# A change to a kernel

A Trainium2 kernel in Tile for eight cores. Each change is traced through the code before it is run; then its result is given, and at the end why.

## The inputs

From the reference program:

~~~python
D_MODEL = 1024
BATCH = 1
SEQ = 512
DEPTH = 1
CHUNK = 64
GMLP_BLOCK = 128
GMLP_GROUPS = 8
GMLP_WIDTH = D_MODEL
GMLP_GROUP_WIDTH = GMLP_WIDTH // GMLP_GROUPS
HEAD_DIM = 64
N_HEADS = D_MODEL // HEAD_DIM
N_KV_HEADS = 4
WINDOW = 128
WINDOW_CHUNKS = WINDOW // CHUNK
ATTN_WIDTH = N_HEADS * HEAD_DIM
KV_WIDTH = N_KV_HEADS * HEAD_DIM
IN_SPLITS = (GMLP_WIDTH, GMLP_WIDTH, ATTN_WIDTH, KV_WIDTH, KV_WIDTH, D_MODEL, D_MODEL)
IN_WIDTH = sum(IN_SPLITS)
N_GROUPS = 4
EXPERTS_PER_GROUP = 8
N_EXPERTS = N_GROUPS * EXPERTS_PER_GROUP
TOP_K = 2
D_EXPERT = D_MODEL // 2
EPS = 1e-6
NEG_INF = -1e30
kernel_name = "hybrid_gmlp_swa_hmoe_block"
_drawn_inputs = setup_float32
def setup_float32(seed: int = 0) -> dict:
    key = jax.random.key(0)
    ks = jax.random.split(key, 24)
    f32 = jnp.float32
    L = DEPTH
    def nrm(k, shape, scale):
        return jax.random.normal(k, shape, f32) * scale
    return {
        "x": nrm(ks[0], (BATCH, SEQ, D_MODEL), 1.0),
        "norm_mix_g": 1.0 + nrm(ks[1], (L, D_MODEL), 0.02),
        "w_in": nrm(ks[2], (L, D_MODEL, IN_WIDTH), D_MODEL ** -0.5),
        "gate_bias": nrm(ks[3], (L, 2 * D_MODEL), 0.1),
        "gmlp_ln_g": 1.0 + nrm(ks[4], (L, GMLP_WIDTH), 0.02),
        "gmlp_ln_b": nrm(ks[5], (L, GMLP_WIDTH), 0.02),
        "gmlp_w_s": nrm(ks[6], (L, GMLP_GROUPS, GMLP_BLOCK, GMLP_BLOCK), 0.5 * GMLP_BLOCK ** -0.5),
        "gmlp_b_s": 1.0 + nrm(ks[7], (L, GMLP_GROUPS, GMLP_BLOCK), 0.1),
        "attn_sinks": nrm(ks[8], (L, N_HEADS), 0.5),
        "w_branch_a": nrm(ks[9], (L, GMLP_WIDTH, D_MODEL), GMLP_WIDTH ** -0.5),
        "w_branch_b": nrm(ks[10], (L, ATTN_WIDTH, D_MODEL), ATTN_WIDTH ** -0.5),
        "w_out": nrm(ks[11], (L, D_MODEL, D_MODEL), D_MODEL ** -0.5),
        "norm_ffn_g": 1.0 + nrm(ks[12], (L, D_MODEL), 0.02),
        "w_router_group": nrm(ks[13], (L, D_MODEL, N_GROUPS), D_MODEL ** -0.5),
        "b_router_group": nrm(ks[14], (L, N_GROUPS), 0.01),
        "w_router_expert": nrm(ks[15], (L, D_MODEL, N_EXPERTS), D_MODEL ** -0.5),
        "b_router_expert": nrm(ks[16], (L, N_EXPERTS), 0.01),
        "w_gate": nrm(ks[17], (L, N_EXPERTS, D_MODEL, D_EXPERT), D_MODEL ** -0.5),
        "w_up": nrm(ks[18], (L, N_EXPERTS, D_MODEL, D_EXPERT), D_MODEL ** -0.5),
        "w_down": nrm(ks[19], (L, N_EXPERTS, D_EXPERT, D_MODEL), D_EXPERT ** -0.5),
        "norm_final_g": 1.0 + nrm(ks[20], (D_MODEL,), 0.02),
    }
def setup_float32(seed=0):
    import zlib
    import numpy as np
    out = dict(_drawn_inputs(seed))
    spreads = {}
    factors = {'gmlp_ln_g': 3.913,
     'gmlp_ln_b': 4.912,
     'attn_sinks': 3.509,
     'b_router_group': 4.166,
     'b_router_expert': 3.314,
     'norm_final_g': 2.95}
    for name, (base, spread) in spreads.items():
        noise = np.random.default_rng([zlib.crc32(name.encode()), seed]).standard_normal(out[name].shape)
        drawn = base * np.exp(spread * noise) if base else spread * noise
        out[name] = __import__('jax').numpy.asarray(drawn.astype(out[name].dtype))
    for name, factor in factors.items():
        out[name] = (out[name] * factor).astype(out[name].dtype)
    return out
def setup_inputs():
    return {k: jnp.asarray(v).astype(jnp.bfloat16) for k, v in setup_float32(0).items()}
~~~

## The kernel

This version passes the check below.

~~~python
import numpy as np
import ml_dtypes
from concourse import mybir
import concourse.bass as bass
BF = mybir.dt.bfloat16
F32 = mybir.dt.float32
ACT = mybir.ActivationFunctionType
OP = mybir.AluOpType
AX = mybir.AxisListType
EPS = 1e-6
NEG = -1e30
CAP = 64
def input_shard_spec():
    E = ("core_a", "core_b", "hbm")
    C = ("core_a", "core_b")
    return {
        "gmlp_ln_g": (None, C),
        "gmlp_ln_b": (None, C),
        "gmlp_w_s": (None, C, None, None),
        "gmlp_b_s": (None, C, None),
        "attn_sinks": (None, C),
        "w_branch_a": (None, None, C),
        "w_branch_b": (None, None, C),
        "w_gate": (None, E, None, None),
        "w_up": (None, E, None, None),
        "w_down": (None, E, None, None),
    }
def _const_bf():
    p = np.arange(128)
    ident = np.eye(128)
    ltri = ((p[:, None] % 64) < (p[None, :] % 64)) * 1.0
    comb = ((p[:, None] % 64) == (p[None, :] % 64)) * 1.0
    ones = np.ones((128, 128))
    iota = np.broadcast_to(np.arange(1, CAP + 1), (128, CAP))
    return np.concatenate([ident, ltri, comb, ones, iota], 1).astype(ml_dtypes.bfloat16)
def _dist():
    i = np.arange(128)[:, None]
    j = np.arange(192)[None, :]
    dist = np.abs(i + 64 - j).astype(np.float32)
    valid = np.where(i < 64, j < 128, j >= 64)
    d = np.where(valid, dist, 1e32)
    def perm(t, h):
        return np.concatenate([t[:, 64:], t[:, :64]][::1 - 2 * h], 1)
    return np.stack([perm(d, h) for h in range(2)], 1).astype(ml_dtypes.bfloat16)
def _first():
    return np.stack([np.full((1, 64), NEG), np.zeros((1, 64))]).astype(ml_dtypes.bfloat16)
def _slopes():
    return -np.power(2.0, -8.0 * (np.arange(16) + 1) / 16).astype(np.float32).reshape(4, 4)
WINDOWS = {"start": 2, "a": 2, "b": 3, "m": 4, "c": 99}
def kernel(tc, ins, outs):
    nc = tc.nc
    G = [list(range(8))]
    cbf_d = nc.inline_tensor(_const_bf(), name="const_bf")
    dist_d = nc.inline_tensor(_dist(), name="dist_tab")
    first_d = nc.inline_tensor(_first(), name="first_tab")
    slope_d = nc.inline_tensor(_slopes(), name="slope_tab")
    V, S, P, T = nc.vector, nc.scalar, nc.gpsimd, nc.tensor
    dma = nc.sync.dma_start
    pid = nc.sync.partition_id()
    bit = nc.sync.snap(pid % 2)
    cg = nc.sync.snap(pid // 2)
    w_in = ins["w_in"]
    DEP = mybir.DependencyInfo(mybir.DependencyClass.Sync, mybir.DependencyReason.DATA)
    ORD = mybir.DependencyInfo(mybir.DependencyClass.NoSync, mybir.DependencyReason.DATA)
    with tc.sbuf_pool(name="sb", bufs=1) as sb, tc.psum_pool(name="ps", bufs=8) as psp:
        def tl(name, shape, dt=BF, tag=None, bufs=None):
            kw = {}
            if tag:
                kw["tag"] = tag
            if bufs:
                kw["bufs"] = bufs
            return sb.tile(shape, dt, name=name, **kw)
        def bank(name, shape=(128, 512), dt=F32):
            return psp.tile(list(shape), dt, name=name, tag="bank")
        with tc.high_priority():
            pidv = nc.vector.partition_id()
            bitv = nc.vector.snap(pidv % 2)
            offv = [nc.vector.snap((1 - bitv) * 128), nc.vector.snap(bitv * 256)]
            pidt = nc.tensor.partition_id()
            offt = [nc.tensor.snap((1 - pidt % 2) * 128), nc.tensor.snap((pidt % 2) * 256)]
        st_all = tl("st_all", [128, 8, 12], F32)
        a_all = tl("a_all", [128, 8, 256])
        b_all = tl("b_all", [128, 8, 256])
        m_all = tl("m_all", [128, 8, 64])
        hn_all = tl("hn_all", [128, 8, 512])
        c_all = tl("c_all", [128, 8, 4], F32)
        y_all = [a_all, b_all]
        ho = hn_all[:].rearrange("p (j r) (u f) -> p j r u f", j=2, u=2)
        o_all = [ho[:, j].rearrange("p r u f -> p (r u) f") for j in range(2)]
        shared = dict(st=st_all, a=a_all, b=b_all, m=m_all, hn=hn_all, c=c_all,
                      y0=y_all[0], y1=y_all[1], o0=o_all[0], o1=o_all[1])
        bufs = [st_all, a_all, b_all, m_all, hn_all, c_all]
        wz = tl("wz", [128, 512])
        V.memset(wz[:], 0.0)
        wj = tl("wj", [128, 8], F32)
        warm = bank("warm")
        wd = tl("wd", [128, 2])
        for i in range(2):
            V.tensor_copy(wd[:, i:i + 1], wz[:, bass.ds(offv[i], 1)])
            T.matmul(warm[:, 0:128], wz[:, 0:128], wz[:, bass.ds(offt[i], 128)], start=True, stop=True)
        V.tensor_copy(wd[:, 0:1], wz[:, bass.ds(bitv, 1)])
        def warm_pe(n):
            for _ in range(n):
                T.matmul(warm[:], wz[:, 0:128], wz[:], start=True, stop=True)
        x_sb = tl("x_sb", [128, 3, 1024], tag="t8a")
        xw = ins["x"][0]
        adma = nc.scalar.dma_start
        cbf = tl("cbf", [128, 512 + CAP])
        dd = tl("dd", [128, 2, 192])
        sm = tl("sm", [8, 128])
        sm2 = tl("sm2", [8, 128])
        adma(out=cbf[:], in_=cbf_d[:, :])
        adma(out=dd[:], in_=dist_d[:, :, :])
        adma(out=sm[:], in_=ins["norm_mix_g"][0].rearrange("(k p) -> k p", p=128))
        S.activation(wj[:], wz[:, 0:8], ACT.Gelu)
        for b in range(2):
            dma(out=x_sb[:, 1 + b, :], in_=xw[bass.ds(bit * 256 + b * 128, 128), :])
        ident = cbf[:, 0:128]
        ltri = cbf[:, 128:256]
        comb = cbf[:, 256:384]
        ones = cbf[:, 384:512]
        iota = cbf[:, 512:512 + CAP]
        def wcols(t, off, n):
            return dma(out=t, in_=w_in[0, :, bass.ds(off, n)].rearrange("(k p) n -> p k n", p=128))
        wv = tl("wv", [128, 8, 320], tag="t5")
        wqu = tl("wqu", [128, 2, 8, 256], tag="t8d")
        wq, wu = wqu[:, 0], wqu[:, 1]
        wk = tl("wk", [128, 8, 128])
        wgg = tl("wgg", [128, 2, 8, 256], tag="t8e")
        wcols(wv[:, :, 0:256], cg * 256 + 1024, 256)
        dma(out=x_sb[:, 0, :], in_=xw[bass.ds((2 - bit) * 128, 128), :])
        wcols(wk[:, :, 0:64], cg * 64 + 3072, 64)
        wcols(wq, cg * 256 + 2048, 256)
        wcols(wu, cg * 256, 256)
        fm = tl("fm", [1, 64])
        dma(out=fm[:], in_=first_d[bass.ds(bit, 1)].rearrange("o p j -> (o p) j"))
        sk = tl("sk", [128, 4])
        dma(out=sk[:], in_=ins["attn_sinks"][0].partition_broadcast(128))
        nsl = tl("nsl", [128, 4], F32)
        dma(out=nsl[:], in_=slope_d[bass.ds(cg, 1)].rearrange("o h -> (o h)").partition_broadcast(128))
        wcols(wv[:, :, 256:320], cg * 64 + 3328, 64)
        ws = tl("ws", [128, 2, 128])
        dma(out=ws[:], in_=ins["gmlp_w_s"][0].rearrange("g i j -> i g j"))
        bs = tl("bs", [128, 2, 128])
        dma(out=bs[:], in_=ins["gmlp_b_s"][0].partition_broadcast(128))
        gbv = ins["gate_bias"][0].rearrange("(r p) -> r p", p=128)
        dma(out=sm2[0:2, :], in_=gbv[bass.ds(cg * 2, 2), :])
        dma(out=sm2[2:4, :], in_=gbv[bass.ds(cg * 2 + 8, 2), :])
        dma(out=sm2[4:6, :], in_=ins["gmlp_ln_g"][0].rearrange("(r p) -> r p", p=128))
        dma(out=sm2[6:8, :], in_=ins["gmlp_ln_b"][0].rearrange("(r p) -> r p", p=128))
        wcols(wgg[:, 0], cg * 256 + 3584, 256)
        wcols(wgg[:, 1], cg * 256 + 4608, 256)
        wa = tl("wa", [128, 8, 256])
        wb = tl("wb", [128, 8, 256])
        dma(out=wa[:], in_=ins["w_branch_a"][0].rearrange("(k p) n -> p k n", p=128))
        lastw = dma(out=wb[:], in_=ins["w_branch_b"][0].rearrange("(k p) n -> p k n", p=128))
        wo = tl("wo", [128, 8, 1024], tag="t16")
        wor = ins["w_out"][0].rearrange("(k p) n -> p k n", p=128)
        pieces = [(wo[:, 2 * i:2 * i + 2, :], wor[:, 2 * i:2 * i + 2, :]) for i in range(4)]
        wge, wue = [], []
        for e in range(4):
            for nm, lst in (("w_gate", wge), ("w_up", wue)):
                t = tl(f"{nm}{e}", [128, 8, 512])
                src = ins[nm][0, e].rearrange("(k p) n -> p k n", p=128)
                pieces += [(t[:, 4 * i:4 * i + 4, :], src[:, 4 * i:4 * i + 4, :]) for i in range(2)]
                lst.append(t)
        state = {"next": 0, "last": lastw}
        def release(point, after=None):
            n = WINDOWS[point]
            for i in range(n):
                if state["next"] >= len(pieces):
                    return
                dst, src = pieces[state["next"]]
                state["next"] += 1
                d = dma(out=dst, in_=src)
                tc.add_manual_dep(d.ins, state["last"].ins.name, ORD, reason="weights in order")
                if i == 0 and after is not None:
                    tc.add_manual_dep(d.ins, after.ins.name, DEP, reason="keep the queues free for an exchange")
                state["last"] = d
        release("start")
        xo = tl("xo", [128, 512])
        gf = tl("gf", [128, 512])
        gl = tl("gl", [128, 512])
        def half(t, hf):
            return t.rearrange("(j u f) -> u j f", j=2, u=2)[hf]
        for hf in range(2):
            hp_ = slice(hf * 64, hf * 64 + 64)
            for j in range(2):
                c0 = j * 512 + hf * 256
                dma(out=xo[hp_, j * 256:j * 256 + 256], in_=xw.rearrange("(p r) d -> r p d", r=8)[bass.ds(pid, 1), :, c0:c0 + 256].rearrange("o p d -> (o p) d"))
            dma(out=gf[hp_, :].rearrange("p (j f) -> p j f", j=2), in_=half(ins["norm_ffn_g"][0], hf).partition_broadcast(64))
            dma(out=gl[hp_, :].rearrange("p (j f) -> p j f", j=2), in_=half(ins["norm_final_g"], hf).partition_broadcast(64))
        wr = tl("wr", [128, 2, 4, 36])
        wrg = tl("wrg", [128, 2, 16])
        wre = tl("wre", [128, 2, 128])
        for a in range(2):
            for t, nm in ((wrg, "w_router_group"), (wre, "w_router_expert")):
                dma(out=t[a * 64:a * 64 + 64], in_=ins[nm][0, a * 512:a * 512 + 512].rearrange("(h p j) n -> p h (j n)", h=2, j=4))
        P.tensor_copy(wr[:, :, :, 0:4], wrg[:].rearrange("p h (j n) -> p h j n", j=4))
        P.tensor_copy(wr[:, :, :, 4:36], wre[:].rearrange("p h (j n) -> p h j n", j=4))
        br = tl("br", [128, 36])
        dma(out=br[:, 0:4], in_=ins["b_router_group"][0].partition_broadcast(128))
        dma(out=br[:, 4:36], in_=ins["b_router_expert"][0].partition_broadcast(128))
        def add_down():
            wd01 = tl("wd01", [128, 2, 4, 1024], tag="t16")
            wd2 = tl("wd2", [128, 4, 1024], tag="t8a")
            wd3 = tl("wd3", [128, 4, 1024], tag="t8e")
            wde = [wd01[:, 0], wd01[:, 1], wd2[:], wd3[:]]
            for j in range(2):
                for e in (2, 3, 0, 1):
                    src = ins["w_down"][0, e].rearrange("(k p) n -> p k n", p=128)
                    pieces.append((wde[e][:, :, j * 512:j * 512 + 512], src[:, :, j * 512:j * 512 + 512]))
            return wde
        nh = tl("nh", [128, 4], F32)
        P.memset(nh[:], -0.5)
        def rsqrt(out, in_, scale, n=1):
            t = tl(out.name + "_t", [128, n], F32)
            V.tensor_scalar(t[:], in_, scale, EPS, OP.mult, OP.add)
            P.tensor_tensor(out[:], t[:], nh[:, 0:n], OP.pow)
        ms = tc.manual_schedule(engines={mybir.EngineType.PE, mybir.EngineType.Activation, mybir.EngineType.DVE, mybir.EngineType.Pool})
        with ms, tc.collective(replica_groups=G, shared_outs=[t[:] for t in bufs], sems=len(shared)) as cc:
            sems = dict(zip(shared, cc.sems))
            def bcast(key, src, **kw):
                inc = cc.remote_dma_broadcast_einops(shared[key][:], src, remote_sem=sems[key], **kw)
                cc.wait_inc(sems[key], inc, acquire=[shared[key][:]])
                return cc.last_trigger
            A2A = dict(rearrange="R p S f -> S p R f")
            AG = dict(repeat="R p f -> S p R f")
            smt_ps = bank("smt_ps", [128, 8], BF)
            T.transpose(smt_ps[:], sm[:], ident[0:8, 0:8])
            gmix = tl("gmix", [128, 8], F32)
            V.tensor_copy(gmix[:], smt_ps[:])
            combf = tl("combf", [128, 128], F32)
            P.tensor_copy(combf[:], comb)
            ss = tl("ss", [128, 3], F32)
            rx = [tl(f"rx{b}", [128, 1], F32) for b in range(3)]
            drh = tl("drh", [128, 3, 128])
            drl = tl("drl", [128, 3, 128])
            xT = tl("xT", [128, 8, 384])
            def warm_on(t, n):
                f = t[:]
                while len(f.shape) > 2:
                    f = f.rearrange("p a b -> p (a b)") if len(f.shape) == 3 else f.rearrange("p a b c -> p (a b c)")
                for _ in range(n):
                    T.matmul(warm[:], wz[:, 0:128], f, start=True, stop=True)
            def transpose_in(b):
                sq = tl(f"sq{b}", [128, 1024], tag="sq", bufs=1)
                S.activation(sq[:], x_sb[:, b, :], ACT.Square, accum_out=ss[:, b:b + 1])
                tp = bank(f"xt_ps{b}", [128, 8, 128], BF)
                for k in range(8):
                    T.transpose(tp[:, k, :], x_sb[:, b, k * 128:(k + 1) * 128], ident)
                return tp
            def transpose_out(b, tp):
                V.tensor_tensor(xT[:, :, b * 128:(b + 1) * 128], tp[:],
                                gmix[:].unsqueeze(2).to_broadcast([128, 8, 128]), OP.mult)
            def diag_r(b):
                V.tensor_scalar(drh[:, b, :], ident, rx[b][:], None, OP.mult)
                V.scalar_tensor_tensor(drl[:, b, :], ident, rx[b][:], drh[:, b, :], OP.mult, OP.subtract)
            warm_pe(4)
            tps = [transpose_in(b) for b in (1, 2)]
            transpose_out(1, tps[0])
            rsqrt(rx[1], ss[:, 1:2], 1.0 / 1024)
            transpose_out(2, tps[1])
            rsqrt(rx[2], ss[:, 2:3], 1.0 / 1024)
            v_sb = tl("v_sb", [128, 2, 256])
            va_sb = tl("va_sb", [128, 3, 64])
            st = tl("st", [128, 12], F32)
            vps = []
            for b in range(2):
                vp = bank(f"v_ps{b}", [128, 256])
                vps.append(vp)
                for k in range(8):
                    T.matmul(vp[:], xT[:, k, (b + 1) * 128:(b + 2) * 128], wv[:, k, 0:256], start=(k == 0), stop=(k == 7))
            tp0 = transpose_in(0)
            for b in range(2):
                S.activation(v_sb[:, b, :], vps[b][:], ACT.Gelu, scale=rx[b + 1][:])
            V.tensor_copy(wk[:, :, 64:128], wk[:, :, 0:64])
            diag_r(1)
            rsqrt(rx[0], ss[:, 0:1], 1.0 / 1024)
            diag_r(2)
            for b in range(2):
                V.bn_stats(st[:, b * 6:b * 6 + 6], v_sb[:, b, :])
            bcast("st", st[:], **AG)
            transpose_out(0, tp0)
            diag_r(0)
            def proj(w, name, rhs):
                pp = bank(name, [128, 2, 256])
                for c in range(2):
                    for k in range(8):
                        T.matmul(pp[:, c, :], w[:, k, c * 128:(c + 1) * 128], rhs(k), start=(k == 0), stop=(k == 7))
                return pp
            kT = tl("kT", [128, 320])
            qT = tl("qT", [128, 2, 256])
            uT = tl("uT", [128, 2, 256])
            qp = proj(wq, "q_ps", lambda k: xT[:, k, 128:384])
            rb_ps = bank("rb_ps", [128, 384])
            T.matmul(rb_ps[:], ones, drh[:].rearrange("p b t -> p (b t)"), start=True, stop=False)
            T.matmul(rb_ps[:], ones, drl[:].rearrange("p b t -> p (b t)"), start=False, stop=True)
            rB = tl("rB", [128, 384], F32)
            S.copy(rB[:], rb_ps[:])
            rB2 = rB[:, 128:384].unsqueeze(1).to_broadcast([128, 2, 256])
            nsink = tl("nsink", [128, 8], F32)
            V.tensor_scalar(nsink[:].rearrange("p (h b) -> p h b", h=4), sk[:].unsqueeze(2).to_broadcast([128, 4, 2]), -1.0, None, OP.mult)
            tbb = tl("tbb", [128, 2, 4, 192], tag="t6")
            tbh, tbl = tbb[:, 0], tbb[:, 1]
            for n in range(2):
                V.tensor_scalar(tbh[:, n], dd[:, n % 2], nsl[:, n:n + 1], None, OP.mult)
                V.scalar_tensor_tensor(tbl[:, n], dd[:, n % 2], nsl[:, n:n + 1], tbh[:, n], OP.mult, OP.subtract)
            for n in range(2, 4):
                tf = tl(f"tf{n}", [128, 192], F32, tag="tf", bufs=1)
                P.tensor_scalar(tf[:], dd[:, n % 2], nsl[:, n:n + 1], None, OP.mult)
                P.tensor_copy(tbh[:, n], tf[:])
                P.tensor_tensor(tbl[:, n], tf[:], tbh[:, n], OP.subtract)
            kp = bank("k_ps", [128, 320])
            for k in range(8):
                T.matmul(kp[:], wk[:, k, :], xT[:, k, 64:384], start=(k == 0), stop=(k == 7))
            vap = bank("va_ps", [128, 3, 64])
            for b in range(3):
                for k in range(8):
                    T.matmul(vap[:, b, :], xT[:, k, b * 128:(b + 1) * 128], wv[:, k, 256:320], start=(k == 0), stop=(k == 7))
            smt2_ps = bank("smt2_ps", [128, 8], BF)
            T.transpose(smt2_ps[:], sm2[:], ident[0:8, 0:8])
            wsT_ps = bank("wsT_ps", [128, 2, 128], BF)
            for g in range(2):
                T.transpose(wsT_ps[:, g, :], ws[:, g, :], ident)
            up = proj(wu, "u_ps", lambda k: xT[:, k, 128:384])
            V.scalar_tensor_tensor(qT[:], qp[:], 0.125, rB2, OP.mult, OP.mult)
            V.tensor_tensor(kT[:], kp[:], rB[:, 64:384], OP.mult)
            for b in range(3):
                V.tensor_scalar(va_sb[:, b, :], vap[:, b, :], rx[b][:], None, OP.mult)
            smt = tl("smt", [128, 8], F32)
            V.tensor_copy(smt[:], smt2_ps[:])
            gbh = tl("gbh", [128, 4], F32)
            V.tensor_scalar(gbh[:], smt[:, 0:4], 0.5, None, OP.mult)
            wsT = tl("wsT", [128, 2, 128])
            V.tensor_copy(wsT[:], wsT_ps[:])
            V.memset(wsT[64:128, :, 0:64], 0.0)
            va2_ps = bank("va2_ps", [64, 2, 64])
            T.matmul(va2_ps[:], ident[64:128, 64:128], va_sb[64:128, 0:2, :], start=True, stop=True)
            va2 = tl("va2", [64, 2, 64])
            rs_ps = bank("rs_ps", [128, 2, 128])
            T.matmul(rs_ps[:], ones, wsT[:], start=True, stop=True)
            stx = tl("stx", [128, 4, 12], F32)
            V.tensor_copy(stx[:], st_all[:].rearrange("p (c s) f -> p s c f", s=2)[:, bass.ds(bitv, 1)].rearrange("p o c f -> p (o c) f"))
            mv = tl("mv", [128, 2, 2], F32)
            for b in range(2):
                V.bn_aggr(mv[:, b, :], stx[:, :, b * 6:b * 6 + 6])
            rv = tl("rv", [128, 2], F32)
            rsqrt(rv, mv[:, :, 1], 1.0, 2)
            uf = tl("uf", [128, 2, 256], F32, tag="t2", bufs=2)
            V.tensor_tensor(uf[:], up[:], rB2, OP.mult)
            S.activation(uT[:], uf[:], ACT.Gelu)
            vn = tl("vn", [128, 2, 256])
            for b in range(2):
                V.tensor_scalar(vn[:, b, :], v_sb[:, b, :], mv[:, b, 0:1], rv[:, b:b + 1], OP.subtract, OP.mult)
            V.tensor_copy(va2[:], va2_ps[:])
            ebias = tl("ebias", [128, 2, 128], F32)
            for g in range(2):
                V.scalar_tensor_tensor(ebias[:, g, :], rs_ps[:, g, :], smt[:, 6 + g:7 + g], bs[:, g, :], OP.mult, OP.add)
            sp = [[None, None], [None, None]]
            pr = tl("pr", [128, 2, 2, 384])
            mx = tl("mx", [128, 8], F32)
            nmx = tl("nmx", [128, 8], F32)
            es = tl("es", [128, 8], F32)
            den = tl("den", [128, 8], F32)
            rden = tl("rden", [128, 8], F32)
            def scores(c):
                for h in range(2):
                    s_ = bank(f"s_ps{c}{h}", [128, 2, 192])
                    sp[c][h] = s_
                    for t in (tbh, tbl):
                        T.matmul(s_[:], ident, t[:, 2 * c + h].unsqueeze(1).to_broadcast([128, 2, 192]), start=(t is tbh), stop=False)
                    f0 = 128 if h == 0 else 0
                    T.matmul(s_[:, 0, f0:f0 + 64], ones[0:1, :], fm[:], start=False, stop=False)
                for b in range(2):
                    for part in range(2):
                        for h in range(2):
                            hs = slice(h * 64, h * 64 + 64)
                            m0, p0 = (0, 128) if h == 0 else (64, 0)
                            q_ = qT[hs, c, b * 128:(b + 1) * 128]
                            if part == 0:
                                T.matmul(sp[c][h][:, b, m0:m0 + 128], q_, kT[hs, b * 128 + 64:b * 128 + 192], start=False, stop=False)
                            else:
                                T.matmul(sp[c][h][:, b, p0:p0 + 64], q_, kT[hs, b * 128:b * 128 + 64], start=False, stop=(b == 1))
            def row_max(c):
                for h in range(2):
                    n = c * 4 + h * 2
                    V.tensor_reduce(mx[:, n:n + 2], sp[c][h][:], AX.X, OP.max)
                    V.scalar_tensor_tensor(nmx[:, n:n + 2], mx[:, n:n + 2], -1.0, nsink[:, n:n + 2], OP.mult, OP.min)
                V.tensor_tensor(es[:, c * 4:c * 4 + 4], nmx[:, c * 4:c * 4 + 4], nsink[:, c * 4:c * 4 + 4], OP.subtract)
            def exps(c):
                n = c * 4
                for h in range(2):
                    for b in range(2):
                        i = n + h * 2 + b
                        S.activation(pr[:, c, b, h * 192:h * 192 + 192], sp[c][h][:, b, :], ACT.Exp,
                                     bias=nmx[:, i:i + 1], accum_out=den[:, i:i + 1])
                S.activation(es[:, n:n + 4], es[:, n:n + 4], ACT.Exp)
            def normalize(c):
                n = c * 4
                V.tensor_tensor(den[:, n:n + 4], den[:, n:n + 4], es[:, n:n + 4], OP.add)
                V.reciprocal(rden[:, n:n + 4], den[:, n:n + 4])
                for b in range(2):
                    for h in range(2):
                        i = n + h * 2 + b
                        pv = pr[:, c, b, h * 192:h * 192 + 192]
                        V.tensor_scalar(pv, pv, rden[:, i:i + 1], None, OP.mult)
            att = [bank("att_ps0", [128, 256]), None]
            pts = {}
            def values_t(c):
                for b in range(2):
                    ptp = bank(f"pt_ps{c}{b}", [128, 3, 128], BF)
                    for i in range(3):
                        T.transpose(ptp[:, i, :], pr[:, c, b, i * 128:(i + 1) * 128], ident)
                    pt = tl(f"pt{c}{b}", [128, 3, 128], tag="pt", bufs=4)
                    (V.tensor_copy if b == 0 else S.copy)(pt[:], ptp[:])
                    pts[c, b] = pt
            def values(c):
                for b in range(2):
                    for h in range(2):
                        o = att[c][h * 64:h * 64 + 64, b * 128:(b + 1) * 128]
                        T.matmul(o, va_sb[:, b + 1, :], pts[c, b][:, 2 * h, :], start=True, stop=False)
                        lp_ = va2[:, b, :] if h == 0 else va_sb[64:128, b, :]
                        T.matmul(o, lp_, pts[c, b][h * 64:h * 64 + 64, 1, :], start=False, stop=True)
            scores(0)
            sv = bank("sv_ps", [128, 2, 2, 128])
            for b in range(2):
                for g in range(2):
                    T.matmul(sv[:, g, b, :], vn[:, b, g * 128:(g + 1) * 128], wsT[:, g, :], start=True, stop=True)
            scores(1)
            row_max(0)
            exps(0)
            svs = tl("svs", [128, 2, 2, 128], F32, tag="t2", bufs=2)
            a_src = tl("a_src", [128, 4, 2, 2, 128], tag="t5")
            for g in range(2):
                V.scalar_tensor_tensor(svs[:, g], sv[:, g], smt[:, 4 + g:5 + g],
                                       ebias[:, g, :].unsqueeze(1).to_broadcast([128, 2, 128]), OP.mult, OP.add)
            row_max(1)
            exps(1)
            normalize(0)
            tg = [tl(f"tg{i}", [128, 2, 256], F32) for i in range(2)]
            gps = [None, None]
            def gate(i, c):
                if c == 0:
                    gps[i] = bank(f"g_ps{i}", [128, 2, 256])
                for b in range(2):
                    for k in range(8):
                        T.matmul(gps[i][:, c, b * 128:(b + 1) * 128], wgg[:, i, k, c * 128:(c + 1) * 128],
                                 xT[:, k, bass.ds(offt[b], 128)], start=(k == 0), stop=(k == 7))
            def gate_act(i):
                V.tensor_tensor(tg[i][:], gps[i][:], rBG[:].rearrange("p b t -> p (b t)").unsqueeze(1).to_broadcast([128, 2, 256]), OP.mult)
                for c in range(2):
                    S.activation(tg[i][:, c], tg[i][:, c], ACT.Tanh, bias=gbh[:, 2 * i + c:2 * i + c + 1], scale=0.5)
            rBG = tl("rBG", [128, 2, 128], F32)
            gate(0, 0)
            gate(0, 1)
            values_t(0)
            V.tensor_tensor(a_src[:, 0].rearrange("p b g t -> p g b t"), svs[:],
                            uT[:].rearrange("p g (b t) -> p g b t", b=2), OP.mult)
            fa = a_src[:].rearrange("p q s c t -> p q (s c t)")
            V.tensor_copy(fa[:, 1:3], fa[:, 0:1].to_broadcast([128, 2, 512]))
            si = V.tensor_copy(fa[:, 3], fa[:, 0])
            def flat(src):
                return src[:].rearrange("p q s c t -> p (q s) (c t)")
            bcast("a", flat(a_src), **A2A)
            release("a", after=si)
            gate(1, 0)
            values(0)
            normalize(1)
            att_src = tl("att_src", [128, 4, 2, 2, 128], tag="t8a")
            def att_out(c):
                ap = att[c][:].rearrange("p (b t) -> p b t", b=2)
                V.tensor_copy(att_src[:, 0, :, c], ap)
                S.copy(att_src[:, 1, :, c], ap)
                si = V.tensor_copy(att_src[:, 2, :, c], att_src[:, 0, :, c])
                S.copy(att_src[:, 3, :, c], att_src[:, 1, :, c])
                return si
            values_t(1)
            att_out(0)
            att[1] = bank("att_ps1", [128, 256])
            gate(1, 1)
            values(1)
            si = att_out(1)
            bcast("b", flat(att_src), **A2A)
            release("b", after=si)
            for i in range(2):
                V.tensor_copy(rBG[:, i, :], rB[:, bass.ds(offv[i], 128)])
            gate_act(0)
            gate_act(1)
            yab = [[bank(f"y{n}_ps{c}", [128, 256]) for c in range(2)] for n in "ab"]
            m1 = tl("m1", [128, 2, 256], F32, tag="t2", bufs=2)
            m2 = tl("m2", [128, 2, 256], F32, tag="t2", bufs=2)
            m_src = tl("m_src", [128, 8, 4, 16])
            for i, (w, al, mm) in enumerate(((wa, a_all, m1), (wb, b_all, m2))):
                alv = al[:].rearrange("p (q s) (c t) -> p q c s t", s=2, c=2)
                for c in range(2):
                    yy = yab[i][c]
                    for k in range(8):
                        T.matmul(yy[:], w[:, k, c * 128:(c + 1) * 128], alv[:, k // 2, k % 2], start=(k == 0), stop=(k == 7))
                    if i == 1 and c == 1:
                        warm_pe(4)
                    V.scalar_tensor_tensor(mm[:, c], tg[i][:, c], 1.0, yy[:], OP.add, OP.mult)
                    if i == 1:
                        mi = V.tensor_tensor(m_src[:, :, 2 * c:2 * c + 2].rearrange("p s b i -> p b i s"),
                                             m1[:, c].rearrange("p (b i s) -> p b i s", b=2, s=8),
                                             m2[:, c].rearrange("p (b i s) -> p b i s", b=2, s=8), OP.add)
            bcast("m", m_src[:].rearrange("p s b i -> p s (b i)"), **A2A)
            warm_on(m_src, 4)
            mal = tl("mal", [128, 4, 4, 2, 16])
            mav = m_all[:].rearrange("p (c s) (b i) -> p c s b i", s=2, b=4)
            V.tensor_copy(mal[:, :, :, 0, :], mav[:, :, 0])
            release("m", after=mi)
            S.copy(mal[:, :, :, 1, :], mav[:, :, 1])
            malf = mal[:].rearrange("p g (c b) s i -> p (g c) (b s i)", c=2)
            h = tl("h", [128, 512], F32)
            hg = tl("hg", [128, 512])
            nf_s = tl("nf_s", [128, 2], F32)
            nf_ps = bank("nf_ps", [128, 1])
            for j in range(2):
                js = slice(j * 256, j * 256 + 256)
                hp = bank(f"h_ps{j}", [128, 256])
                for k in range(8):
                    for hf in range(2):
                        c0 = j * 512 + hf * 256
                        T.matmul(hp[hf * 64:hf * 64 + 64, :], malf[:, k, :], wo[:, k, c0:c0 + 256], start=(k == 0), stop=(k == 7))
                V.scalar_tensor_tensor(h[:, js], hp[:], 0.5, xo[:, js], OP.mult, OP.add)
                sqj = tl(f"nf_sq{j}", [128, 256], tag="sq", bufs=1)
                S.activation(sqj[:], h[:, js], ACT.Square, accum_out=nf_s[:, j:j + 1])
                V.tensor_tensor(hg[:, js], h[:, js], gf[:, js], OP.mult)
            for j in range(2):
                T.matmul(nf_ps[:], combf[:], nf_s[:, j:j + 1], start=(j == 0), stop=(j == 1))
            rh = tl("rh", [128, 1], F32)
            rsqrt(rh, nf_ps[:], 1.0 / 1024)
            hnT_ps = bank("hnT_ps", [128, 4, 128], BF)
            for j in range(4):
                T.transpose(hnT_ps[:, j, :], hg[:].rearrange("q (p j) -> q j p", j=4)[:, j, :], ident)
            hnT = tl("hnT", [128, 4, 128])
            V.tensor_copy(hnT[:], hnT_ps[:])
            hn = tl("hn", [128, 512])
            V.scalar_tensor_tensor(hn[:], h[:], rh[:], gf[:], OP.mult, OP.mult)
            bcast("hn", hn[:], **AG)
            lp = bank("l_ps", [128, 36])
            for d in range(2):
                for k in range(8):
                    hf, j = divmod(k, 4)
                    T.matmul(lp[d * 64:d * 64 + 64, :], hnT[:, j, hf * 64:hf * 64 + 64], wr[:, hf, j, :], start=(k == 0), stop=(k == 7))
            warm_on(hn, 7)
            lg = tl("lg", [128, 36], F32)
            V.scalar_tensor_tensor(lg[:], lp[:], rh[:], br[:], OP.mult, OP.add)
            ngm = tl("ngm", [128, 1], F32)
            V.tensor_reduce(ngm[:], lg[:, 0:4], AX.X, OP.max, negate=True)
            ge = tl("ge", [128, 4], F32)
            gs = tl("gs", [128, 1], F32)
            S.activation(ge[:], lg[:, 0:4], ACT.Exp, bias=ngm[:], accum_out=gs[:])
            goff = tl("goff", [128, 4], F32)
            V.tensor_scalar(goff[:], lg[:, 0:4], ngm[:], 0.0, OP.add, OP.is_lt)
            el = tl("el", [128, 4, 8], F32)
            V.scalar_tensor_tensor(el[:], goff[:].unsqueeze(2).to_broadcast([128, 4, 8]), NEG,
                                   lg[:, 4:36].rearrange("p (g e) -> p g e", g=4), OP.mult, OP.add)
            elf = el[:].rearrange("p g e -> p (g e)")
            t8 = tl("t8", [128, 8], F32)
            V.max(t8[:], elf)
            nv1 = tl("nv1", [128, 1], F32)
            V.tensor_scalar(nv1[:], t8[:, 0:1], -1.0, None, OP.mult)
            ee = tl("ee", [128, 32], F32)
            S.activation(ee[:], elf, ACT.Exp, bias=nv1[:])
            se = tl("se", [128, 32], F32)
            ed = tl("ed", [128, 1], F32)
            V.scalar_tensor_tensor(se[:], elf, t8[:, 1:2], ee[:], OP.is_ge, OP.mult, accum_out=ed[:])
            V.tensor_tensor(ed[:], ed[:], gs[:], OP.mult)
            rd = tl("rd", [128, 1], F32)
            V.reciprocal(rd[:], ed[:])
            cw = tl("cw", [128, 32], F32)
            ci = V.tensor_scalar(cw[:], se[:], rd[:], None, OP.mult)
            bcast("c", cw[:], rearrange="R p (S e) -> S p R e")
            cb = tl("cb", [128, 8, 4])
            V.tensor_copy(cb[:], c_all[:])
            mk = tl("mk", [128, 8, 4])
            V.tensor_scalar(mk[:], c_all[:], 0.0, None, OP.is_gt)
            wde = add_down()
            release("c", after=ci)
            pos = bank("pos_ps", [128, 8, 4])
            T.matmul(pos[:].rearrange("p r e -> p (r e)"), ltri[0:64, :], mk[0:64].rearrange("p r e -> p (r e)"), start=True, stop=False)
            for r in range(7):
                T.matmul(pos[:, r + 1:, :], ones[0:64, :], mk[0:64, r:r + 1, :].to_broadcast([64, 7 - r, 4]), start=False, stop=(r == 6))
            psel = tl("psel", [128, 8, 4])
            V.scalar_tensor_tensor(psel[:], pos[:], 1.0, mk[:], OP.add, OP.mult)
            moe = tl("moe", [128, 2, 2048], tag="t8d")
            oh = moe[:, 0].rearrange("p (r e s) -> p r e s", r=8, e=4)
            ohf = moe[:, 0].rearrange("p (r q) -> p r q", r=8)
            for r in range(8):
                V.tensor_tensor(oh[:, r], psel[:, r].unsqueeze(2).to_broadcast([128, 4, CAP]),
                                                       iota.unsqueeze(1).to_broadcast([128, 4, CAP]), OP.is_equal)
            xe = tl("xe", [128, 8, 256], tag="t6")
            xp = [[bank(f"xe_ps{j2}{hf}", [128, 2, 256]) for hf in range(2)] for j2 in range(2)]
            for r in range(8):
                for j in range(4):
                    for hf in range(2):
                        hs = slice(hf * 64, hf * 64 + 64)
                        T.matmul(xp[j // 2][hf][:, j % 2, :], hn_all[hs, r, j * 128:(j + 1) * 128], ohf[hs, r, :], start=(r == 0 and j % 2 == 0), stop=(r == 7 and j % 2 == 1))
            for j2 in range(2):
                V.tensor_copy(xe[:, 4 * j2:4 * j2 + 2, :], xp[j2][0][:])
                S.copy(xe[:, 4 * j2 + 2:4 * j2 + 4, :], xp[j2][1][:])
            ohT = tl("ohT", [128, 2, 8, 64])
            for g in range(2):
                op_ = bank(f"ohT_ps{g}", [128, 8, 64], BF)
                for r in range(8):
                    T.transpose(op_[:, r, :], ohf[0:64, r, g * 128:(g + 1) * 128], ident[0:64, 0:64])
                V.tensor_copy(ohT[:, g], op_[:])
            sw_ps = bank("sw_ps", [128, 2, 4])
            for g in range(2):
                for r in range(8):
                    T.matmul(sw_ps[:, g, :], ohf[0:64, r, g * 128:(g + 1) * 128], cb[0:64, r, :], start=(r == 0), stop=(r == 7))
            sw = tl("sw", [128, 2], F32)
            for g in range(2):
                for q in range(2):
                    V.tensor_copy(sw[q * 64:q * 64 + 64, g:g + 1], sw_ps[q * 64:q * 64 + 64, g, 2 * g + q:2 * g + q + 1])
            hT = []
            for e in range(4):
                gu = bank(f"gu_ps{e}", [128, 2, 4, CAP])
                for i, w in enumerate((wge[e], wue[e])):
                    for n in range(4):
                        for k in range(8):
                            T.matmul(gu[:, i, n, :], w[:, k, n * 128:(n + 1) * 128], xe[:, k, e * CAP:(e + 1) * CAP], start=(k == 0), stop=(k == 7))
                sg = tl(f"sg{e}", [128, 4, CAP], F32, tag="sg", bufs=2)
                S.activation(sg[:], gu[:, 0], ACT.Silu)
                t = tl(f"hT{e}", [128, 4, CAP])
                V.tensor_tensor(t[:], sg[:], gu[:, 1], OP.mult)
                hT.append(t)
            ye = moe[:, 1].rearrange("p (j g f) -> p j g f", j=2, g=2)
            ysb = tl("ysb", [128, 2, 8, 256], tag="t8b")
            fp = bank("f_ps", [128, 2, 256])
            h2 = tl("h2", [128, 2, 256], F32, tag="t2", bufs=2)
            for j in range(2):
                for g in (1, 0):
                    yp = bank(f"ye_ps{j}{g}", [128, 2, 256])
                    for hf in range(2):
                        for n in range(4):
                            for q in range(2):
                                e = 2 * g + q
                                c0 = j * 512 + hf * 256
                                lastye = T.matmul(yp[q * 64:q * 64 + 64, hf, :], hT[e][:, n, :], wde[e][:, n, c0:c0 + 256], start=(n == 0), stop=(n == 3))
                    V.tensor_scalar(ye[:, j, g, 0:256], yp[:, 0, :], sw[:, g:g + 1], None, OP.mult)
                    S.activation(ye[:, j, g, 256:512], yp[:, 1, :], ACT.Copy, scale=sw[:, g:g + 1])
                for rp in range(4):
                    yp = bank(f"y_ps{j}{rp}", [128, 2, 256])
                    for ri in range(2):
                        for g in (1, 0):
                            for hf in range(2):
                                ym = T.matmul(yp[hf * 64:hf * 64 + 64, ri, :], ohT[:, g, rp * 2 + ri, :], ye[:, j, g, hf * 256:hf * 256 + 256], start=(g == 1), stop=(g == 0))
                                tc.add_manual_dep(ym.ins, lastye.ins.name, ORD, reason="down projections first")
                    if rp % 2:
                        S.copy(ysb[:, j, 2 * rp:2 * rp + 2, :], yp[:])
                    else:
                        V.tensor_copy(ysb[:, j, 2 * rp:2 * rp + 2, :], yp[:])
                bcast(f"y{j}", ysb[:, j], **A2A)
            hv = h[:].rearrange("p (j f) -> p j f", j=2)
            nl_s = tl("nl_s", [128, 2], F32)
            nl_ps = bank("nl_ps", [128, 1])
            hg2 = tl("hg2", [128, 2, 256], F32, tag="t2", bufs=2)
            for j in range(2):
                for r in range(8):
                    T.matmul(fp[:, j, :], ident, y_all[j][:, r, :], start=(r == 0), stop=(r == 7))
                V.tensor_tensor(h2[:, j, :], fp[:, j, :], hv[:, j, :], OP.add)
                sqj = tl(f"nl_sq{j}", [128, 256], tag="sq", bufs=1)
                S.activation(sqj[:], h2[:, j, :], ACT.Square, accum_out=nl_s[:, j:j + 1])
                T.matmul(nl_ps[:], combf[:], nl_s[:, j:j + 1], start=(j == 0), stop=(j == 1))
                V.tensor_tensor(hg2[:, j, :], h2[:, j, :], gl[:, j * 256:(j + 1) * 256], OP.mult)
            rl = tl("rl", [128, 1], F32)
            rsqrt(rl, nl_ps[:], 1.0 / 1024)
            outv = outs[0][0].rearrange("(p r) f -> p r f", r=8)
            for j in range(2):
                on = tl(f"on{j}", [128, 256])
                V.tensor_scalar(on[:], hg2[:, j, :], rl[:], None, OP.mult)
                bcast(f"o{j}", on[:], **AG)
                for hf in range(2):
                    c0 = j * 512 + hf * 256
                    dma(out=outv[:, :, c0:c0 + 256], in_=o_all[j][hf * 64:hf * 64 + 64])
~~~

## The check

Each version is built for the chip and then run in the instruction-level simulator with its race detector on. The run must end, and the outputs must be finite and agree with the reference within bounds. A version can fail by a data race, a semaphore race, a deadlock, NaN or inf, wrong values, a read of memory that it has not written, or a refusal by the build. The simulator fills memory that was never written with NaN and refuses most reads of bytes that still belong to an earlier tile. Tile gives a tile its slot at its first write; tiles of one tag take their slots in the order in which the code first writes them, while other ready work may be reordered; a deadlock over slots is found when the kernel is built.

## Change 1, to the kernel above

~~~diff
--- before.py
+++ after.py
@@ -46,13 +46,14 @@
     return np.stack([np.full((1, 64), NEG), np.zeros((1, 64))]).astype(ml_dtypes.bfloat16)
 def _slopes():
     return -np.power(2.0, -8.0 * (np.arange(16) + 1) / 16).astype(np.float32).reshape(4, 4)
-WINDOWS = {"start": 2, "a": 2, "b": 3, "m": 4, "c": 99}
+WINDOWS = {"start": 4, "a": 1, "b": 3, "m": 4, "c": 99}
 def kernel(tc, ins, outs):
     nc = tc.nc
     G = [list(range(8))]
     cbf_d = nc.inline_tensor(_const_bf(), name="const_bf")
     dist_d = nc.inline_tensor(_dist(), name="dist_tab")
     first_d = nc.inline_tensor(_first(), name="first_tab")
+    hsel_d = nc.inline_tensor(np.kron(np.eye(2), np.ones((1, 64))).astype(ml_dtypes.bfloat16), name="half_sel")
     slope_d = nc.inline_tensor(_slopes(), name="slope_tab")
     V, S, P, T = nc.vector, nc.scalar, nc.gpsimd, nc.tensor
     dma = nc.sync.dma_start
@@ -181,23 +182,22 @@
         xo = tl("xo", [128, 512])
         gf = tl("gf", [128, 512])
         gl = tl("gl", [128, 512])
-        def half(t, hf):
-            return t.rearrange("(j u f) -> u j f", j=2, u=2)[hf]
         for hf in range(2):
             hp_ = slice(hf * 64, hf * 64 + 64)
             for j in range(2):
                 c0 = j * 512 + hf * 256
                 dma(out=xo[hp_, j * 256:j * 256 + 256], in_=xw.rearrange("(p r) d -> r p d", r=8)[bass.ds(pid, 1), :, c0:c0 + 256].rearrange("o p d -> (o p) d"))
-            dma(out=gf[hp_, :].rearrange("p (j f) -> p j f", j=2), in_=half(ins["norm_ffn_g"][0], hf).partition_broadcast(64))
-            dma(out=gl[hp_, :].rearrange("p (j f) -> p j f", j=2), in_=half(ins["norm_final_g"], hf).partition_broadcast(64))
+        gr = tl("gr", [2, 2, 512], tag="mk2", bufs=1)
+        dma(out=gr[:, 0, :].rearrange("u (j f) -> u j f", j=2), in_=ins["norm_ffn_g"][0].rearrange("(j u f) -> u j f", j=2, u=2))
+        dma(out=gr[:, 1, :].rearrange("u (j f) -> u j f", j=2), in_=ins["norm_final_g"].rearrange("(j u f) -> u j f", j=2, u=2))
+        hsel = tl("hsel", [2, 128])
+        dma(out=hsel[:], in_=hsel_d[:, :])
         wr = tl("wr", [128, 2, 4, 36])
         wrg = tl("wrg", [128, 2, 16])
         wre = tl("wre", [128, 2, 128])
         for a in range(2):
             for t, nm in ((wrg, "w_router_group"), (wre, "w_router_expert")):
                 dma(out=t[a * 64:a * 64 + 64], in_=ins[nm][0, a * 512:a * 512 + 512].rearrange("(h p j) n -> p h (j n)", h=2, j=4))
-        P.tensor_copy(wr[:, :, :, 0:4], wrg[:].rearrange("p h (j n) -> p h j n", j=4))
-        P.tensor_copy(wr[:, :, :, 4:36], wre[:].rearrange("p h (j n) -> p h j n", j=4))
         br = tl("br", [128, 36])
         dma(out=br[:, 0:4], in_=ins["b_router_group"][0].partition_broadcast(128))
         dma(out=br[:, 4:36], in_=ins["b_router_expert"][0].partition_broadcast(128))
@@ -483,10 +483,16 @@
             si = att_out(1)
             bcast("b", flat(att_src), **A2A)
             release("b", after=si)
+            P.tensor_copy(wr[:, :, :, 0:4], wrg[:].rearrange("p h (j n) -> p h j n", j=4))
+            P.tensor_copy(wr[:, :, :, 4:36], wre[:].rearrange("p h (j n) -> p h j n", j=4))
             for i in range(2):
                 V.tensor_copy(rBG[:, i, :], rB[:, bass.ds(offv[i], 128)])
             gate_act(0)
             gate_act(1)
+            for i, t in enumerate((gf, gl)):
+                gb_ps = bank(f"gb_ps{i}")
+                T.matmul(gb_ps[:], hsel[:], gr[:, i, :], start=True, stop=True)
+                S.copy(t[:], gb_ps[:])
             yab = [[bank(f"y{n}_ps{c}", [128, 256]) for c in range(2)] for n in "ab"]
             m1 = tl("m1", [128, 2, 256], F32, tag="t2", bufs=2)
             m2 = tl("m2", [128, 2, 256], F32, tag="t2", bufs=2)
@@ -544,7 +550,7 @@
                 for k in range(8):
                     hf, j = divmod(k, 4)
                     T.matmul(lp[d * 64:d * 64 + 64, :], hnT[:, j, hf * 64:hf * 64 + 64], wr[:, hf, j, :], start=(k == 0), stop=(k == 7))
-            warm_on(hn, 7)
+            warm_on(hn, 14)
             lg = tl("lg", [128, 36], F32)
             V.scalar_tensor_tensor(lg[:], lp[:], rh[:], br[:], OP.mult, OP.add)
             ngm = tl("ngm", [128, 1], F32)
@@ -624,7 +630,7 @@
                             T.matmul(gu[:, i, n, :], w[:, k, n * 128:(n + 1) * 128], xe[:, k, e * CAP:(e + 1) * CAP], start=(k == 0), stop=(k == 7))
                 sg = tl(f"sg{e}", [128, 4, CAP], F32, tag="sg", bufs=2)
                 S.activation(sg[:], gu[:, 0], ACT.Silu)
-                t = tl(f"hT{e}", [128, 4, CAP])
+                t = tl(f"hT{e}", [128, 4, CAP], tag="pt", bufs=4)
                 V.tensor_tensor(t[:], sg[:], gu[:, 1], OP.mult)
                 hT.append(t)
             ye = moe[:, 1].rearrange("p (j g f) -> p j g f", j=2, g=2)
@@ -639,20 +645,18 @@
                             for q in range(2):
                                 e = 2 * g + q
                                 c0 = j * 512 + hf * 256
-                                lastye = T.matmul(yp[q * 64:q * 64 + 64, hf, :], hT[e][:, n, :], wde[e][:, n, c0:c0 + 256], start=(n == 0), stop=(n == 3))
+                                T.matmul(yp[q * 64:q * 64 + 64, hf, :], hT[e][:, n, :], wde[e][:, n, c0:c0 + 256], start=(n == 0), stop=(n == 3))
                     V.tensor_scalar(ye[:, j, g, 0:256], yp[:, 0, :], sw[:, g:g + 1], None, OP.mult)
                     S.activation(ye[:, j, g, 256:512], yp[:, 1, :], ACT.Copy, scale=sw[:, g:g + 1])
-                for rp in range(4):
-                    yp = bank(f"y_ps{j}{rp}", [128, 2, 256])
-                    for ri in range(2):
-                        for g in (1, 0):
+                yps = [bank(f"y_ps{j}{rp}", [128, 2, 256]) for rp in range(4)]
+                for g in (1, 0):
+                    for rp in range(4):
+                        for ri in range(2):
                             for hf in range(2):
-                                ym = T.matmul(yp[hf * 64:hf * 64 + 64, ri, :], ohT[:, g, rp * 2 + ri, :], ye[:, j, g, hf * 256:hf * 256 + 256], start=(g == 1), stop=(g == 0))
-                                tc.add_manual_dep(ym.ins, lastye.ins.name, ORD, reason="down projections first")
-                    if rp % 2:
-                        S.copy(ysb[:, j, 2 * rp:2 * rp + 2, :], yp[:])
-                    else:
-                        V.tensor_copy(ysb[:, j, 2 * rp:2 * rp + 2, :], yp[:])
+                                T.matmul(yps[rp][hf * 64:hf * 64 + 64, ri, :], ohT[:, g, rp * 2 + ri, :], ye[:, j, g, hf * 256:hf * 256 + 256],
+                                         start=(g == 1 and ri == 0), stop=(g == 0 and ri == 1))
+                        if g == 0:
+                            (S.copy if rp % 2 else V.tensor_copy)(ysb[:, j, 2 * rp:2 * rp + 2, :], yps[rp][:])
                 bcast(f"y{j}", ysb[:, j], **A2A)
             hv = h[:].rearrange("p (j f) -> p j f", j=2)
             nl_s = tl("nl_s", [128, 2], F32)
@@ -671,7 +675,10 @@
             outv = outs[0][0].rearrange("(p r) f -> p r f", r=8)
             for j in range(2):
                 on = tl(f"on{j}", [128, 256])
-                V.tensor_scalar(on[:], hg2[:, j, :], rl[:], None, OP.mult)
+                if j == 0:
+                    V.tensor_scalar(on[:], hg2[:, j, :], rl[:], None, OP.mult)
+                else:
+                    S.activation(on[:], hg2[:, j, :], ACT.Copy, scale=rl[:])
                 bcast(f"o{j}", on[:], **AG)
                 for hf in range(2):
                     c0 = j * 512 + hf * 256
~~~

### Trace

1. The diff, in order.
- `WINDOWS`: "start" 2→4 and "a" 2→1, which changes when weight pieces are issued.
- New DRAM table `hsel_d`, [2,128].
- The broadcast loads of `gf` and `gl` go. New are `gr` [2,2,512] (tag mk2, one slot) and `hsel` [2,128].
- The two Pool copies into `wr` move after `release("b")`, inside the manual schedule.
- Two matmuls into banks `gb_ps0/1`, with ScalarE copies into `gf` and `gl`.
- `warm_on(hn, 14)` replaces 7.
- `hT{e}` joins tag "pt" with 4 slots.
- The combine loop keeps four `y_ps` banks open with g outermost, changes start/stop, and drops a NoSync dependency.
- `on1` is written by ScalarE instead of VectorE.

2. Weight windows. `pieces` holds 4 of `wo` and 16 expert halves before `add_down`. The releases issue 4, 1, 3 and 4, which makes 12; "c" then issues the other 8 plus 8 down pieces, and its 99 covers them. All of `wo` is issued at the start, before `m_all` is needed. `wd01` shares t16 with `wo`, yet its first write is still issued by `release("c", after=ci)`, and the `h_ps` matmuls that read `wo` precede `ci` in the chain. For "a", `i == 0` still attaches the wait on `si`. No piece is lost and no new cycle appears.

3. Does the new table give the same `gf`? `np.kron(np.eye(2), np.ones((1, 64)))` is [2,128]: row 0 is one at columns 0..63, row 1 at 64..127. `gr[u, 0, j*256+f]` receives element j*512+u*256+f. The product at partition p is row p//64, which is what `half(t, hf)` put on partitions hf*64..hf*64+63. Each sum is one bf16 value times 1 plus a zero product, so the fp32 result casts back exactly. Values are equal.

4. Legality of the matmul: stationary [2,128] and moving [2,512], both bf16 at partition 0, K=2. The output is 512 fp32, one bank, with start and stop set. ScalarE reads PSUM and writes bf16 to SBUF, which is allowed. `gr` is filled by two DMAs covering both halves, `hsel` by one; neither DMA depends on an exchange. `gf` is first read by `V.tensor_tensor(hg[:, js], h[:, js], gf[:, js], OP.mult)`, later than its `S.copy`; `gl` is read later still. Tile records the RAW edge for both.

5. Banks at that point: `warm`, `g_ps0`, `g_ps1`, then `gb_ps0/1`, then four `y*_ps`. That is 9 names for 8 slots. Can PE stall for ever? `g_ps` is freed by the `V.tensor_tensor` in `gate_act`, which stands ahead on VectorE and needs only `rBG` and gate matmuls already issued. `gb_ps` is freed by `S.copy`, which follows the tanh calls and needs no later PE work. Earlier `att_ps` banks end at `att_out`. Every blocked slot is released by an instruction earlier in program order.

6. The Pool copies. `wrg` and `wre` are loaded by unconditional DMAs; `wr` is first read by the `l_ps` matmuls, far later. The copies stay within their own partitions and write SBUF only. Pool's next shown compute is the `rsqrt` for `rh`, which needs nothing placed behind a consumer of `wr`. Nothing here waits backward.

7. Is there SBUF room? Sizes per partition, rounded to 32 bytes, old version: shared buffers 17920; `wz`, `wj`, `wd` 1088; t8a 8192; `cbf`, `dd`, `sm`, `sm2` 2432; t5, t8d, `wk`, t8e 23552, making 53184. `fm` to `bs` adds 1216, `wa`, `wb` 8192, t16 16384 and experts 65536, making 144512. `xo` to `nh` adds 4352 and six rsqrt temporaries 192: 149056. `gmix` through `sq` adds 10400: 159456. `v_sb` through `tf` adds 10592: 170048. `smt` through `rBG` adds 18656: 188704. `m_src` through `psel` adds 8352: 197056. `ohT`, `sw`, `sg`, `hT`, t8b add 14368: 211424. The tail adds 1088: 212512. The change adds 2048 (`gr`) and 256 (`hsel`) and removes 2048 (`hT`): 212768. The Trainium skill's SBUF page gives about 208 KiB usable, 212992 bytes. The slack is thin but positive; allocator overhead outside the printed lines is not known.

8. Tag "pt". The slot is max(768, 512) = 768 bytes, four of them. First writes in code order: `pt00`, `pt01`, `pt10`, `pt11`, then `hT0..3`. The `pt` readers end at `values(1)`, long before `hT0`. All four `hT` live through both j trips, and four slots hold them with no fifth claimant.

9. The combine, j=0, rp=0. With g=1, ri=0, hf=0 the start clears the bank on quadrants 0 and 1; hf=1 clears quadrants 2 and 3. Then g=1, ri=1 has no start and writes columns 256..511. Does it add to stale data? The PSUM page of the Trainium skill says a start clears bits over the whole 2 KiB bank on the written quadrants, so these bits are clear and the data is overwritten. At g=0 both ri add to set bits. No second start touches the bank between, because the other rp use other banks, and matmuls complete in program order. The middle trip rp=2 and the last, rp=3, are the same. `if g == 0` copies after ri=1, hf=1, so both halves are complete; all eight ranks reach `ysb`.

10. Banks in the combine: `ye_ps01`, `ye_ps00` and four `y_ps` make 6; the earlier `gu_ps` banks are freed by Silu and multiply. For j=1 two `ye_ps` join four draining `y_ps`. `fp` and `nl_ps` take slots only at their later first writes. The ye scalings precede the `y_ps` copies on VectorE and ScalarE, so each is reachable. The removed dependency was NoSync from matmuls to an earlier matmul on PE, which the manual schedule already covers; no data edge went with it, as `ye` is tracked.

11. `on1`: `S.activation(on[:], hg2[:, j, :], ACT.Copy, scale=rl[:])` uses an fp32 [128,1] pointer, the form used with `sw`. `rl` comes from Pool before it, and `bcast("o1")` reads `on` afterwards. Extra warm matmuls only rewrite `warm`, whose content nobody reads.

12. Weighing: the riskiest new access is the ri=1 write without start into a reused bank, closed by `start=(g == 1 and ri == 0)` being issued first for both halves. The thin SBUF margin is the remaining exposure. The forecast is that the version passes.

Verdict before the run: it passes the check (chance of passing: 86 in 100).

### Result

The version passed the check.

## Why change 1 passed

A near version deadlocked:

~~~text
concourse.bass_interp.DeadlockException: Deadlock detected!
Tile sq1_222 (needed by I-223, InstActivation from kernel.py::248) is waiting for a slot of tag 'sq' of pool 'sb' (bufs=1); all of that tag's slots are held by gr_183.
If the tiles on a line above must be live at the same time, raise bufs= for their tag or give some of them another tag.
Core 0, ins I-234, InstActivation from kernel.py::248 deadlocked waiting for instruction I-223, InstActivation from kernel.py::248 to start in instruction I-234
Core 0, ins I-246, InstTensorScalarPtr from kernel.py::218 deadlocked waiting for instruction I-223, InstActivation from kernel.py::248 to complete in instruction I-246
[cut]
~~~

From that version to this one:

~~~diff
--- before.py
+++ after.py
@@ -188,5 +188,5 @@
                 c0 = j * 512 + hf * 256
                 dma(out=xo[hp_, j * 256:j * 256 + 256], in_=xw.rearrange("(p r) d -> r p d", r=8)[bass.ds(pid, 1), :, c0:c0 + 256].rearrange("o p d -> (o p) d"))
-        gr = tl("gr", [2, 2, 512], tag="sq", bufs=1)
+        gr = tl("gr", [2, 2, 512], tag="mk2", bufs=1)
         dma(out=gr[:, 0, :].rearrange("u (j f) -> u j f", j=2), in_=ins["norm_ffn_g"][0].rearrange("(j u f) -> u j f", j=2, u=2))
         dma(out=gr[:, 1, :].rearrange("u (j f) -> u j f", j=2), in_=ins["norm_final_g"].rearrange("(j u f) -> u j f", j=2, u=2))
@@ -631,5 +631,5 @@
                 sg = tl(f"sg{e}", [128, 4, CAP], F32, tag="sg", bufs=2)
                 S.activation(sg[:], gu[:, 0], ACT.Silu)
-                t = tl(f"hT{e}", [128, 4, CAP])
+                t = tl(f"hT{e}", [128, 4, CAP], tag="pt", bufs=4)
                 V.tensor_tensor(t[:], sg[:], gu[:, 1], OP.mult)
                 hT.append(t)
~~~

The weakest point is the slot of `gr`. DMAs write it during the load phase, and its last reader is `T.matmul(gb_ps[:], hsel[:], gr[:, i, :], start=True, stop=True)` with i=1, after `bcast("b", ...)`. In the near version `gr` carried `tag="sq"` with one slot, so it took the slot before `sq1`. The message says this: `sq1_222` waits, and the slot is "held by gr_183".

`sq1` is the output of the first `Square`, whose `accum_out` gives `ss` and then `rx[1]`. The blocked InstTensorScalarPtr is likely the `V.tensor_scalar` in `rsqrt`. The late matmul that would free `gr` lies behind work that needs `rx`, so the wait closes on itself. The rule, from the message and the stated slot behaviour, is that a tile cannot hold the only slot of its tag when its own release needs an instruction that must first write another tile of that tag.

Here `tag="mk2", bufs=1` gives `gr` a slot that no other printed tile claims. That slot costs 2048 bytes. `hT` moved onto "pt", whose four slots the `pt` tiles have left by then, returns 2048. By the printed tiles the total is 212768 of about 212992 bytes; with separate `hT` tiles it would be 214816. That combination was not run.

On a chip. No chip run of this version is shown, and a pass in the simulator leaves that open.

The trace in hindsight. The forecast was right. Steps 8 and 9 decided most of it: "pt" has four slots for four `hT` tiles after `values(1)`, and the single start per bank half leaves the ri=1 columns clear to be overwritten. Step 7's byte total recounts to 212768; the pass settles its doubt about allocator overhead, since the build accepted the kernel. A gap remains: step 1 names "tag mk2, one slot", but no step checks for another claimant or follows how long `gr` holds its slot, which is what broke the near version. The search of the printed tags shows none.

To carry over. When a tile loaded early and read late is put on an existing tag, check whether a tile of that tag must be written in between, and whether the late read depends on that write. When it gets its own slot instead, add up the bytes if space is tight.
